# A change to a kernel

A Trainium2 kernel in raw Bass. Each change is traced through the code before it is run; then its result is given, and at the end why.

## The inputs

From the reference program:

~~~python
D_MODEL = 1024
BATCH = 1
SEQ = 256
DEPTH = 2
DEC_BATCH = 8
DEC_SEQ = 1
PAST_LEN = 2048
PAGE_SIZE = 128
MLA_HEADS = 4
QK_NOPE = 64
QK_ROPE = 32
QK_HEAD = QK_NOPE + QK_ROPE
V_HEAD = 128
Q_RANK = 384
KV_RANK = 256
ROPE_THETA = 10000.0
GLA_HEADS = 4
GLA_DK = 32
GLA_DV = 64
GLA_GATE_RANK = 16
GLA_TAU = 16.0
GLA_CHUNK = 64
POOL_WINDOWS = (2, 4, 8, 16)
POOL_GROUP = 64
POOL_WIDTH = POOL_GROUP * len(POOL_WINDOWS)
POOL_BUF = max(POOL_WINDOWS) - 1
MLA_OUT = MLA_HEADS * V_HEAD
GLA_OUT = GLA_HEADS * GLA_DV
D_MIX = MLA_OUT + GLA_OUT + POOL_WIDTH
IN_SIZES = (Q_RANK, KV_RANK, QK_ROPE, GLA_HEADS * GLA_DK, GLA_HEADS * GLA_DK, GLA_HEADS * GLA_DV, GLA_GATE_RANK, GLA_OUT, POOL_WIDTH)
D_IN = sum(IN_SIZES)
N_MEM = 256
XA_HEADS = 4
XA_HEAD = D_MODEL // XA_HEADS
D_FF = 4 * D_MODEL
Q_BLOCK = 128
EPS = 1e-6
kernel_name = 'hybrid_mla_gla_pool_decoder_step'
~~~

The reference program's inputs, by name, type and shape:

~~~text
x_prompt: float32 [1, 256, 1024]
x_sample: float32 [8, 1, 1024]
mem_prompt: float32 [1, 256, 1024]
cache_mla_latent: float32 [160, 2, 128, 256]
cache_mla_krope: float32 [160, 2, 128, 32]
state_gla: float32 [8, 2, 4, 32, 64]
state_pool: float32 [8, 2, 15, 256]
cache_mem_k: float32 [8, 2, 256, 4, 256]
cache_mem_v: float32 [8, 2, 256, 4, 256]
page_table: int32 [8, 16]
norm_mix: float32 [2, 1024]
w_in: float32 [2, 1024, 1712]
g_q_lat: float32 [2, 384]
w_uq: float32 [2, 384, 4, 96]
g_kv_lat: float32 [2, 256]
w_uk: float32 [2, 256, 4, 64]
w_uv: float32 [2, 256, 4, 128]
g_qk_q: float32 [2, 96]
g_qk_k: float32 [2, 96]
w_gate_up: float32 [2, 16, 128]
b_gate: float32 [2, 128]
g_gla_out: float32 [2, 64]
w_pool: float32 [2, 4, 64, 64]
pool_scale: float32 [2, 256]
w_out: float32 [2, 1024, 1024]
norm_xa: float32 [2, 1024]
norm_mem: float32 [2, 1024]
w_xq: float32 [2, 1024, 1024]
w_xk: float32 [2, 1024, 1024]
w_xv: float32 [2, 1024, 1024]
g_xq: float32 [2, 256]
g_xk: float32 [2, 256]
w_xo: float32 [2, 1024, 1024]
norm_mlp: float32 [2, 1024]
w_ff1: float32 [2, 1024, 4096]
w_ff2: float32 [2, 4096, 1024]
~~~

## The kernel

This version passes the check below. Parts that the changes do not touch are left out, as marked.

~~~python
import concourse.bass as bass
from concourse import mybir
from contextlib import ExitStack
FP32, F32R = mybir.dt.float32, mybir.dt.float32r
ALU = mybir.AluOpType
ACT = mybir.ActivationFunctionType
AXX = mybir.AxisListType.X
DEPTH, D, P = 2, 1024, 128
KD = D // P
TP, B = 256, 8
T = TP + B
H = 4
NOPE, ROPE = 64, 32
QK = NOPE + ROPE
PG, PAGES = 128, 16
# ... lines 16 to 22 left out
UNIT = 2048
# ... lines 24 to 30 left out
CQ, CKV, KR, GQ, GK, GV, GLOW, GR, UU, NZ = 0, 3, 5, 6, 7, 8, 5, 10, 12, 14
IN_TILES = NZ // 2
G_MIX, G_XA, G_MLP, G_MEM, G_QL, G_KV, G_Q, G_K, G_KR4, B_GATE, G_GLA, G_POOL, G_XQ, G_XK, NG = \
    0, 8, 16, 24, 32, 35, 37, 38, 39, 40, 41, 42, 44, 46, 48
M_UQ, M_UK, M_UV, M_UKT, M_GATE, M_POOL, NMAT = 0, 1152, 1664, 2688, 3712, 3840, 4096
# ... lines 36 to 56 left out
SIGNALS = dict(
# ... lines 58 to 60 left out
    gate_soft=0, gate_exp=0, soft_exp=0, dec_exp=0, x_exp=0, xs_exp=0,
# ... lines 62 to 65 left out
    gate_in=0, gate_la=0, gate_dec=0, qbd_ready=0, att_ready=0, gvs_ready=0, gst_ready=0, gla_state=0, gla_raw=0, mix_side=0,
# ... lines 67 to 79 left out
def decoder(nc, units, xt, memt, pages, table, gains, mats, consts, gstate, pstate, pstate_nat,
            o_y, o_lat, o_kr, o_glap, o_glas, o_u, o_pool, o_mk, o_mv, gvs):
    ctx = ExitStack()
    with ctx:
# ... lines 84 to 94 left out
        sq, sq_r = twin("sq", [P, KD, T])
# ... lines 96 to 101 left out
        mat = sb("mat", [P, NMAT])
        con = sb("con", [P, NC])
        gall = sb("gall", [P, DEPTH, NG])
        gain = sb("gain", [P, NG])
        ones = sb("ones", [P, P])
        latT, latT_r = twin("latT", [P, PAGES, 256])
        big, big_r = twin("big", [P, 2 * PAGES * 288])
# ... lines 109 to 131 left out
        sprod = sb("sprod", [QK, H, B])
        gqk = sb("gqk", [P, 4])
        ptab = sb("ptab", [1, B * PAGES], mybir.dt.int32)
        nmx = sb("nmx", [P, H, 2])
        psum_p = sb("psum_p", [P, H, 2])
        bl = sb("bl", [P, 4])
# ... lines 138 to 143 left out
        def within(t, at, *shape):
            names = "abc"[:len(shape)]
            n = 1
            for k in shape:
                n *= k
            v = t[:, at:at + n]
            return v.rearrange(f"p ({' '.join(names)}) -> p {' '.join(names)}", **dict(zip(names, shape)))
        sq_f, qkA_f, qkB_f, xg_f, mix_f, z_f = (v[:, :, :].rearrange("p k t -> p (k t)") for v in (sq, qkA, qkB, xg, mix, z))
        latT_f = latT[:, :, :].rearrange("p g c -> p (g c)")
        lat = within(big, 0, 2, PAGES, 288)
        ring_f = ring[:, :, :].rearrange("p s n -> p (s n)")
        raw, normed, att, gvn, S, kendn, vb, qbd = (within(ring_f, 0, 6, TP), within(ring_f, 1536, 6, TP), within(ring_f, 3072, 4, 256),
                                                    within(ring_f, 4096, 4, 256), within(ring_f, 5120, 4, 256),
                                                    within(ring_f, 6144, 4, P), within(ring_f, 6656, B, 64), within(ring_f, 7168, 4, TP))
        pT = within(ring_f, 0, 4, 384)
        pooled, gst = within(y, 2 * T, 2, T), within(tmp, 2 * T, B, 64)
        kmT, vm = within(latT_f, 0, 8, NM), within(latT_f, 2048, 2, D)
        kraw = within(qkA_f, 0, 8, NM)
        vp = within(m, 0, 2, 512)
        o4 = within(qkB_f, 1024, 256)
        krQ = within(qkA_f, 1216, PAGES, ROPE)
        ssm = tmp[:, 512:512 + NM]
        sS, squares = within(xg_f, 0, 4, 384), within(xg_f, 0, 6, TP)
        psq = [qkA_f[:, 0:512], qkA_f[:, 512:1024], qkB_f[:, 1536:2048]]
        krS, krC = within(qkB_f, 0, 4, PG), within(qkB_f, 512, 4, PG)
        wa, wb = within(mix_f, 0, 2, 400), within(mix_f, 4 * T, 2, 400)
# ... lines 170 to 172 left out
        of_sample = tuple(m[:, c:c + 64] for c in (592, 528, 656))
        of_decode = tuple(qkA_f[:, c:c + 64] for c in (1088, 1024, 1152))
        s_sq5 = of_sample[2][:, 0:5 * B].rearrange("p (k b) -> p k b", b=B)
        s_raw, s_sq, s_norm, s_cos, s_rot = (within(m, c, 2, H * B)[0:QK] for c in (720, 784, 848, 912, 976))
        q_sin, q_swap = s_raw[:, 0, :], s_raw[:, 1, :]
        xS, xP = within(qkA_f, 0, 4, 2, NM), within(sq_f, 0, 4, 2, NM)
        hot = within(xg_f, 0, 2, B * H, B * H)
        hot_diag = [within(xg_f, 0, 2, (B * H) ** 2)[:, :, 32 * h::P + 1] for h in range(H)]
        xsS, xsP, xsO = m[:, 0:NM], y[:, 0:NM], tmp[:, 0:NM]
        mg = xg
        L_BC, L_EB, L_ENB, L_EKE, L_QD, L_KD, L_KE, L_A = range(8)
        L_SOFT = L_KE
        ident, swap, swap4, b64, rep = (con[:, c:c + P] for c in (C_ID, C_SWAP, C_SWAP4, C_B64, C_REP))
        hm = con[:, C_HM:C_HM + 4]
        band = [con[:, C_BAND + 96 - 32 * h:C_BAND + 224 - 32 * h] for h in range(H)]
        pick = [ident[:, 32 * h:32 * h + 1].broadcast_to([P, P]) for h in range(H)]
        turns = con[:, C_COS:C_COS + 2 * T].rearrange("p (n t) -> p n t", n=2)
        cosP, sinP = turns[:, 0, 0:TP], turns[:, 1, 0:TP]
        cos_s, sin_s = turns[0:QK, 0, TP:TP + 1], turns[0:QK, 1, TP:TP + 1]
        gates = sq
        w_uq = within(mat, M_UQ, 3, H, QK)
        w_uk, w_uv, w_ukt, w_pool = (within(mat, c, n, k) for c, n, k in
                                     ((M_UK, 2, 256), (M_UV, 2, 512), (M_UKT, 4, 256), (M_POOL, 2, P)))
        latT_rf, qkB_rf, sq_rf = (v[:, :, :].rearrange("p k t -> p (k t)") for v in (latT_r, qkB_r, sq_r))
        hi_mix = [within(big_r, UNIT * s, UNIT) for s in range(SLOTS)]
        wide = [within(big, UNIT * s, UNIT) for s in range(SLOTS)]
        wide_v = wide[0:2] + [within(mat, UNIT * s, UNIT) for s in range(2)]
        hi_mk = [within(sq_rf, 0, UNIT), hi_mix[1], within(latT_rf, 0, UNIT), within(latT_rf, UNIT, UNIT)]
        z_rf = z_r.rearrange("p k t -> p (k t)")
        mix_rf = mix_r.rearrange("p k t -> p (k t)")
        hi_a, hi_b = within(qkB_rf, 0, UNIT), within(mix_rf, 0, UNIT)
# ... lines 204 to 210 stand in the diff
        hi_ff, lo_ff = within(big_r, 0, 32, T), area_r
        hid = within(y, 0, 4, T)
        sems = {name: sem(name) for name in SIGNALS}
        dve_step, act_step, pool_step = sem("dve_step"), sem("act_own"), sem("pool_step")
        unit_in = [sem(f"unit_in{s}") for s in range(SLOTS)]
        wide_in = [sem(f"wide_in{s}") for s in range(SLOTS)]
        mat_in = [sem(f"mat_in{s}") for s in range(2)]
        lt_in = [sem(f"lt_in{g}") for g in range(4)]
        lat_in = [sem(f"lat_in{s}") for s in range(2)]
        half_in, x_in = sem("half_in"), [sem(f"x_in{a}") for a in range(2)]
# ... lines 221 to 223 left out
        passed = {e: sem(f"passed_{e}") for e in ("pool", "sp", "pe", "dve", "act")}
        stored, copied, gvs_out, gvs_in, tab_in = (sem(n) for n in ("stored", "copied", "gvs_out", "gvs_in", "tab_in"))
        block = ctx.enter_context(nc.Block())
        def page_numbers(engine, first):
            return nc.values_load_multi_w_load_instructions(
                ptab[0:1, bass.ds(first, PAGES)], engines=(engine,), min_val=0, max_val=pages.shape[0] // DEPTH - 1,
                skip_runtime_bounds_check_because="a page's number names a page of the pool, and the DMA checks its bounds itself")[1]
        @block.sync
        def _(sp):
            at = Counts(sems, SIGNALS)
            for l in range(DEPTH):
                def load_units(n, first, slot=0):
                    for i in range(n):
                        s = (slot + i) % SLOTS
                        sp.wait_ge(sems["unit_used"], at["unit_used"].free())
                        sp.dma_start(ring[:, s, :], units[bass.ds(l * UNITS + first + i, 1), :, :]
                                     .rearrange("a p n -> p (a n)")).then_inc(unit_in[s], 16)
                def load_memory(part, first):
                    for b in range(B - 2) if part else KEYS_LOADED:
# ... lines 243 to 245 left out
                        if part:
                            sp.wait_ge(sems["wide_used"], at["wide_used"].next())
                        sp.dma_start(wide[b - SLOTS], units[bass.ds(l * UNITS + first + b, 1), :, :]
                                     .rearrange("a p n -> p (a n)")).then_inc(wide_in[b - SLOTS], 16)
                if l == 0:
                    at["unit_used"].free()
                    first = units[0:1, :, :].rearrange("a p n -> p (a n)")
                    sp.dma_start(ring[:, 0, 0:HALF], first[:, 0:HALF]).then_inc(half_in, 16)
                    for a in range(2):
                        sp.dma_start(xT[:, 4 * a:4 * a + 4, :], xt[:, 4 * a:4 * a + 4, :]).then_inc(x_in[a], 16)
                    sp.dma_start(ring[:, 0, HALF:UNIT], first[:, HALF:UNIT]).then_inc(unit_in[0], 16)
                    load_units(IN_TILES - 1, 1, 1)
                else:
                    load_units(IN_TILES, 0)
                sp.wait_ge(sems["unit_used"], at["unit_used"].free())
                sp.sem_inc(unit_in[IN_TILES % SLOTS], 16)
                sp.wait_ge(tab_in, 16)
                sp.sem_inc(passed["sp"], 1)
                for b in range(B):
                    at_page = page_numbers(mybir.EngineType.SP, b * PAGES)
                    for pg in range(PAGES):
                        src = pages[bass.ds(at_page[pg] * DEPTH + l, 1), :, :].rearrange("a p n -> p (a n)")
                        if pg % 2 == 0:
                            sp.wait_ge(sems["pair_ready"], at["pair_ready"].free())
                        sp.dma_start(latT[:, pg, :], src[:, 0:256]).then_inc(lt_in[pg // 4], 16)
                        if b == B - 1 and pg == 7:
                            sp.wait_ge(sems["soft_t"], l + 1)
# ... lines 273 to 278 stand in the diff
                load_memory(0, before_xk)
                for s in (2, 3):
                    sp.dma_start(wide_v[s], units[bass.ds(l * UNITS + before_xk + U_XK + SLOTS + s, 1), :, :]
                                 .rearrange("a p n -> p (a n)")).then_inc(mat_in[s - 2], 16)
                load_memory(1, before_xk + U_XK)
                load_units(U_XO + U_FF1 + U_FF2, before_xk + U_XK + U_XV)
                at["wide_used"].next(SLOTS + 2)
            sp.wait_ge(sems["x_new"], 3 * DEPTH + 1)
            sp.dma_start(o_y, xT[:, :, :]).then_inc(y_out, 16)
            sp.wait_ge(y_out, 16)
        @block.gpsimd
        def _(pool):
            at = Counts(sems, SIGNALS)
            steps = [0]
            def wait_ge(semaphore, value):
                pool.wait_ge(semaphore, value)
                pool.sem_inc(passed["pool"], 1)
            def step(ins):
                ins.then_inc(pool_step, 1)
                steps[0] += 1
                wait_ge(pool_step, at_step(steps[0]))
            at_step = lambda n: n
            step(pool.memset(ones[:, :], 1.0))
# ... lines 302 to 309 left out
            for l in range(DEPTH):
                steps[0] = 0
                at_step = lambda n: STEP0 + l * POOL_STEPS + n
                def load(at_page, s, pgs):
                    for pg in pgs:
                        pool.dma_start(lat[:, s, pg, :], pages[bass.ds(at_page[pg] * DEPTH + l, 1), :, 256:544]
                                       .rearrange("a p n -> p (a n)")).then_inc(lat_in[s], 16)
                wait_ge(sems["x_new"], 3 * l + 1)
                pool.dma_start(mat[:, :], mats[bass.ds(l, 1), :, :].rearrange("a p n -> p (a n)")).then_inc(layer_in, 16)
# ... lines 319 to 326 left out
                wait_ge(sems["z_ready"], NZ * l + 8)
                load(at_page, 0, range(PAGES))
                wait_ge(sems["gvs_ready"], l + 1)
                pool.dma_start(gvs, gvs_n).then_inc(gvs_out, 16)
                wait_ge(sems["z_ready"], NZ * l + NZ)
# ... lines 332 to 354 left out
                pool.sem_inc(sems["pooled_ready"], 1)
# ... lines 356 to 367 left out
                pool.sem_inc(sems["km_sum"], 1)
                for h in range(H - 1):
                    wait_ge(sems["xq_sq"], H * l + h + 1)
                    step(pool.tensor_tensor(sq[:, 2 * h, :], sq[:, 2 * h, :], sq[:, 2 * h + 1, :], ALU.add))
                    pool.sem_inc(sems["xq_sum"], 1)
# ... lines 373 to 375 left out
        def _(act):
# ... lines 377 to 382 left out
            def step(ins):
                ins.then_inc(act_step, 1)
                act.wait_ge(act_step, own.next())
# ... lines 386 to 389 left out
            def d_power(of, rows, cols):
                act.wait_ge(sems["d_moment"], at["d_moment"].next())
                out, mean = of[0][0:rows, 0:cols], of[1][0:rows, 0:cols]
                step(f(out, mean, ACT.Ln))
                f(out, out, ACT.Exp, scale=-0.5).then_inc(sems["d_root"], 1)
            def split_units(n, his):
                for _ in range(n):
# ... lines 397 to 399 left out
                    f(his[s], ring[:, s, :], ACT.Copy).then_inc(sems["unit_hi"], 1)
            def split_operand(hi, x, g=None):
                for k in range(KD):
                    kw = {} if g is None else dict(scale=gain[:, g + k:g + k + 1])
                    f(hi[:, k, :], x[:, k, :], ACT.Copy, **kw).then_inc(sems["op_hi"], 1)
            def x_high(k, g):
                act.wait_ge(sems["x_part"], at["x_part"].free())
                f(hi_x[:, k, :], xT[:, k, :], ACT.Copy, scale=gain[:, g + k:g + k + 1]).then_inc(sems["op_hi"], 1)
# ... lines 408 to 414 left out
            act.sem_inc(sems["pair_sq"], 2)
            for l in range(DEPTH):
                if l == 0:
                    act.wait_ge(half_in, 16)
                    f(hi_in[0][:, 0:HALF], ring[:, 0, 0:HALF], ACT.Copy).then_inc(sems["half_hi"], 1)
# ... lines 420 to 426 left out
                    f(hi_in[0][:, HALF:UNIT], ring[:, 0, HALF:UNIT], ACT.Copy).then_inc(sems["unit_hi"], 1)
                    split_units(1, hi_in)
                    for k in range(KD):
                        x_square(k)
                    split_units(1, hi_in)
                power(P, T)
                split_units(2 if l else 1, hi_in)
                split_units(2, hi_in2)
                act.wait_ge(sems["z_ready"], NZ * l + 5)
                f(s_sq5, z[:, 0:5, TP:T], ACT.Square).then_inc(sems["s_lat_sq"], 1)
                split_units(1, hi_in2)
                d_power(of_sample, P, 2 * B)
# ... lines 439 to 450 stand in the diff
                for c in range(4):
                    f(gates[:, L_EKE, 64 * c:64 * c + 64], gates[:, L_BC, 64 * c:64 * c + 64], ACT.Exp, bias=bl[:, c:c + 1], scale=-1 / 16)
                f(ea[:, :], gates[:, L_A, TP:T], ACT.Exp, scale=1 / 16).then_inc(sems["gate_exp"], 1)
                act.wait_ge(sems["z_ready"], NZ * l + NZ)
                f(squares[:, 0:5, :], z[:, 0:5, 0:TP], ACT.Square).then_inc(sems["lat_sq"], 1)
                def fill(b, n):
                    if b == 0 and n == 0:
                        act.wait_ge(sems["gate_dec"], l + 1)
                        for h in range(H):
                            last = f(qbd[:, h, :], gates[:, L_QD, 0:TP], ACT.Copy, scale=hm[:, h:h + 1])
                        last.then_inc(sems["qbd_ready"], 1)
# ... lines 462 to 464 left out
                    elif part == 4:
                        act.wait_ge(sems["lat_ready"], l + 1)
                        act.dma_start(o_lat[bass.ds(l, 1), :, :, :].rearrange("a p c t -> (a p) c t"), z[:, CKV:CKV + 2, :]).then_inc(stored, 16)
                        act.dma_start(o_kr[bass.ds(l, 1), :, :].rearrange("a p t -> (a p) t"), z[NOPE:QK, KR, :]).then_inc(stored, 16)
                        act.dma_start(o_u[bass.ds(l, 1), :, :, :].rearrange("a p c t -> (a p) c t"), z[:, UU:UU + 2, :]).then_inc(stored, 16)
                    elif part == 10:
                        act.wait_ge(sems["gla_raw"], l + 1)
                        f(sq[:, 0:2, :], z[:, GV:GV + 2, :], ACT.Square).then_inc(sems["gla_sq"], 1)
# ... lines 473 to 482 left out
                    elif part == 31:
                        act.wait_ge(sems["soft_in"], l + 1)
                        for h in range(H):
                            for a, (c0, c1) in enumerate(((0, P), (P, 384))):
                                last = f(sS[:, h, c0:c1], sS[:, h, c0:c1], ACT.Exp, bias=nmx[:, h, a:a + 1],
                                         scale=QK ** -0.5, accum_out=psum_p[:, h, a:a + 1])
                        last.then_inc(sems["soft_exp"], 1)
                def keys(b, mem=False):
                    for pair in range(PAGES // 2):
# ... lines 492 to 497 left out
                        if b and pair == 1:
                            d_power(of_decode, P, 64)
                        if b and pair == 3:
                            exp(b - 1)
                        if mem and pair == 2:
                            act.wait_ge(mg_in, 16 * (l + 1))
                            act.wait_ge(stored, 16 * (STORES * l + 5))
                            act.sem_inc(passed["act"], 1)
                            if l == 0:
                                f(sq[:, :, 0:NM], mg[:, :, 0:NM], ACT.Square).then_inc(sems["mem_sq"], 1)
                        if mem and pair in (2, 3, 4):
                            for k in ((0, 1, 2), (3, 4), (5, 6, 7))[pair - 2]:
                                f(hi_mem[:, k, :], mg[:, k, 0:NM], ACT.Copy, scale=gain[:, G_MEM + k:G_MEM + k + 1]).then_inc(sems["op_hi"], 1)
# ... lines 511 to 519 left out
                        if pair == 3:
                            if b == 0:
                                act.wait_ge(gvs_out, 16 * (l + 1))
                            act.wait_ge(lat_in[b % 2], 16 * PAGES * (l * (B // 2) + b // 2 + 1))
# ... lines 524 to 526 left out
                def exp(b):
                    act.wait_ge(sems["dec_in"], at["dec_in"].next())
                    f(p_new[:, H * b:H * b + H], scw[:, PAGES, :], ACT.Exp, scale=QK ** -0.5)
                    f(pr[:, :, PR0:PR0 + H], scw[:, 0:PAGES, :], ACT.Exp, scale=QK ** -0.5).then_inc(sems["dec_exp"], 1)
# ... lines 531 to 613 left out
        def _(dve):
# ... lines 615 to 617 left out
            def step(ins):
                ins.then_inc(dve_step, 1)
                dve.wait_ge(dve_step, own.next())
            def wait(name):
                dve.wait_ge(sems[name], at[name].next())
            def tell(name):
                dve.sem_inc(sems[name], 1)
            def tile():
                wait("tile_ready")
                return ps[:, at["tile_ready"].slot, :]
            def freed(ins):
                ins.then_inc(sems["tile_free"], 1)
                dve.wait_ge(sems["tile_free"], at["tile_free"].next())
# ... lines 631 to 644 left out
            def split_unit(his):
                wait("unit_hi")
                s = at["unit_hi"].slot
                v.tensor_tensor(ring_r[:, s, :], ring[:, s, :], his[s].bitcast(FP32), ALU.subtract).then_inc(sems["unit_lo"], 1)
# ... lines 649 to 657 left out
            def x_low(k, g):
                wait("op_hi")
                v.scalar_tensor_tensor(xg_r[:, k, :], xT[:, k, :], gain[:, g + k:g + k + 1], hi_x[:, k, :].bitcast(FP32),
                                       ALU.mult, ALU.subtract).then_inc(sems["op_lo"], 1)
            def x_sum(k):
                wait("x_sq")
                if k:
                    step(v.tensor_tensor(rB[:, :], x_sqs[0] if k == 1 else rB[:, :], x_sqs[k % 4], ALU.add))
                    dve.sem_inc(sems["sq_used"], 2 if k == 1 else 1)
# ... lines 667 to 689 left out
            def gains_of(layer):
                step(v.tensor_copy(gain[:, :], gall[:, bass.ds(layer, 1), :].rearrange("p a n -> p (a n)")))
# ... lines 692 to 698 left out
            dve.sem_inc(sems["tile_free"], 4)
            dve.sem_inc(sems["pair_sc"], 2)
            dve.sem_inc(sems["pair_sum"], 3)
            dve.sem_inc(sems["lat_used"], 2)
            dve.sem_inc(sems["x_new"], 1)
            dve.sem_inc(sems["x_part"], 8)
            dve.sem_inc(sems["sq_used"], 4)
            for l in range(DEPTH):
                if l == 0:
                    gains_of(0)
                    wait("half_hi")
                    v.tensor_tensor(ring_r[:, 0, 0:HALF], ring[:, 0, 0:HALF], hi_in[0][:, 0:HALF].bitcast(FP32),
                                    ALU.subtract).then_inc(sems["half_lo"], 1)
# ... lines 712 to 714 left out
                    v.tensor_tensor(ring_r[:, 0, HALF:UNIT], ring[:, 0, HALF:UNIT], hi_in[0][:, HALF:UNIT].bitcast(FP32),
                                    ALU.subtract).then_inc(sems["unit_lo"], 1)
                    split_unit(hi_in)
                    for k in range(KD):
                        x_sum(k)
                    split_unit(hi_in)
# ... lines 721 to 727 left out
                for i in range(NZ):
                    if i % 2 == 0 and i // 2 < IN_TILES - 2 and (l or i):
                        split_unit(hi_in if i < 4 else hi_in2)
                    freed(v.tensor_tensor(z[:, i, :], tile()[:, 0:T], rB[:, :], ALU.mult))
                    tell("z_ready")
                    if i == 5 and l == 0:
                        dve.wait_ge(con_in, 16)
                        freed(v.tensor_copy(turns[:, :, 0:TP], tile().rearrange("p (n t) -> p n t", n=2)))
                        step(v.tensor_reduce(sel[:, :], ident.rearrange("p (q r) -> p r q", q=4), AXX, ALU.add))
                    elif i == 7:
                        t = tile()
                        step(v.tensor_scalar(of_sample[1][:, 0:B], t[:, 0:B], 1 / 384, EPS, ALU.mult, ALU.add))
                        step(v.tensor_scalar(of_sample[1][:, B:2 * B], t[:, B:2 * B], 1 / 256, EPS, ALU.mult, ALU.add))
                        tell("d_moment")
                        freed(v.tensor_copy(gqk[:, :], t[:, 16:20]))
                    elif i == 8:
                        d_newton(of_sample, P, 2 * B)
                        for k in range(5):
                            c0 = 0 if k < 3 else B
                            step(v.scalar_tensor_tensor(z[:, k, TP:T], z[:, k, TP:T], gain[:, G_QL + k:G_QL + k + 1],
                                                        of_sample[0][:, c0:c0 + B], ALU.mult, ALU.mult))
                        tell("s_lat")
                    elif i == 9:
                        dve.wait_ge(layer_in, 64 * (l + 1))
                        for s in range(2):
                            step(v.tensor_copy(wuq_b[:, s, :, 0:256], w_uk))
                        step(v.tensor_copy(s_raw[NOPE:QK, 1, :].rearrange("p (h b) -> p h b", b=B),
                                           z[NOPE:QK, KR, TP:T].unsqueeze(1).broadcast_to([ROPE, H, B])))
                        t = tile()
# ... lines 757 to 768 stand in the diff
                                                        of_sample[0][0:QK, 32 * j:32 * j + 32], ALU.mult, ALU.mult))
# ... lines 770 to 783 stand in the diff
                        step(v.tensor_scalar(qg[:, :, :], s_rot[0:NOPE, 0, :].rearrange("p (h b) -> p h b", b=B),
                                             gain[0:NOPE, G_K:G_K + 1], None, ALU.mult))
                        step(v.tensor_tensor(sprod[:, :, :], s_rot[:, 0, :].rearrange("p (h b) -> p h b", b=B),
                                             s_rot[:, 1, :].rearrange("p (h b) -> p h b", b=B), ALU.mult))
                        tell("s_ready")
                        freed(v.tensor_copy(gvs_n, tile()[0:B, 0:256]))
                        tell("gvs_ready")
                at["unit_hi"].skip()
                freed(v.tensor_copy(qt[:, :, :, :], tile()[:, 0:64].rearrange("p (c h b) -> p c b h", c=2, h=H)))
                key_queries(0)
                key_queries(1)
# ... lines 795 to 805 left out
                eye = ident[0:B, 0:B].unsqueeze(2).broadcast_to([B, B, H])
                step(v.tensor_tensor(snew[0:B, :, :], t[0:B, 0:32].rearrange("p (h b) -> p b h", h=H), eye, ALU.mult))
                step(v.tensor_scalar(tmp[0:B, 0:B], ident[0:B, 0:B], -1.0, -NEG, ALU.add, ALU.mult))
# ... lines 809 to 811 left out
                step(v.tensor_tensor(gates[:, L_KE, 0:TP], z[:, GK, 0:TP], gates[:, L_EKE, 0:TP], ALU.mult))
                step(v.scalar_tensor_tensor(gates[:, L_QD, 0:TP], z[:, GQ, 0:TP], 32 ** -0.5, gates[:, L_EB, 0:TP], ALU.mult, ALU.mult))
                step(v.tensor_tensor(gates[:, L_KD, 0:TP], z[:, GK, 0:TP], gates[:, L_ENB, 0:TP], ALU.mult))
                tell("gate_dec")
                def state(cs):
                    t = tile()
                    bm = con[:, C_BM:C_BM + 256]
                    for c in cs:
# ... lines 820 to 822 left out
                        elif c % 2:
                            freed(v.scalar_tensor_tensor(S[:, c, :], S[:, c - 1, :], gates[:, L_EB, 64 * c + 63:64 * c + 64], upd, ALU.mult, ALU.add))
                        else:
                            step(v.scalar_tensor_tensor(S[:, c, :], S[:, c - 1, :], gates[:, L_EB, 64 * c + 63:64 * c + 64], upd, ALU.mult, ALU.add))
# ... lines 827 to 832 left out
                def fill(b, n):
# ... lines 834 to 849 left out
                    elif part == 4:
                        local(1)
                        tell("att_ready")
                        for k in range(5):
                            c0 = 0 if k < 3 else TP
                            step(v.scalar_tensor_tensor(z[:, k, 0:TP], z[:, k, 0:TP], gain[:, G_QL + k:G_QL + k + 1], y[:, c0:c0 + TP],
# ... lines 856 to 956 left out
                def scores(b):
# ... lines 958 to 964 left out
                    dve.wait_ge(sems["pair_sc"], at["pair_sc"].next(PAGES // 2))
# ... lines 966 to 991 left out
                def mem_low(ks):
                    for k in ks:
                        wait("op_hi")
                        v.scalar_tensor_tensor(mg_r[:, k, :], mg[:, k, 0:NM], gain[:, G_MEM + k:G_MEM + k + 1], hi_mem[:, k, :].bitcast(FP32),
                                               ALU.mult, ALU.subtract).then_inc(sems["op_lo"], 1)
# ... lines 997 to 1041 left out
                for b in range(B):
                    if b == last:
                        dve.wait_ge(stored, 16 * (STORES * l + 5))
                        dve.sem_inc(passed["dve"], 1)
# ... lines 1046 to 1131 left out
                def low_part(k, c0, c1):
                    wait("op_hi")
                    v.tensor_tensor(mix_r[:, k, c0:c1], mix[:, k, c0:c1], hi_out[:, k, c0:c1].bitcast(FP32),
                                    ALU.subtract).then_inc(sems["op_lo"], 1)
# ... lines 1136 to 1169 left out
                v.tensor_tensor(mix_r[:, :, TP:T], mix[:, :, TP:T], hi_out[:, :, TP:T].bitcast(FP32), ALU.subtract).then_inc(sems["op_lo"], 1)
# ... lines 1171 to 1182 left out
                dve.sem_inc(passed["dve"], 1)
                def low(t):
                    wait("ff_hi")
                    v.tensor_tensor(lo_ff[:, t, :], hid[:, t % 4, :], hi_ff[:, t, :].bitcast(FP32),
                                    ALU.subtract).then_inc(sems["ff_done"], 1)
# ... lines 1188 to 1196 left out
                for k in range(KD):
                    for _ in range(2 if k < 6 else 1):
                        split_unit(hi_mlp)
                    if k == KD - 1 and l < DEPTH - 1:
                        split_unit(hi_in)
                        split_unit(hi_in)
# ... lines 1203 to 1213 left out
        def _(pe):
            at = Counts(sems, SIGNALS)
            mm = nc.tensor.matmul
            def wait(name):
                pe.wait_ge(sems[name], at[name].next())
            def bank():
                pe.wait_ge(sems["tile_free"], at["tile_free"].free())
                return ps[:, at["tile_free"].slot, :]
            owed = []
            def settle():
                while owed:
                    n, name = owed.pop()
                    pe.wait_ge(sems["tile_ready"], n)
                    pe.sem_inc(sems[name], 1)
            def ready(ins, unit=False, of="unit_used"):
                ins.then_inc(sems["tile_ready"], 1)
                settle()
                n = at["tile_ready"].next()
                if unit:
                    owed.append((n, of))
# ... lines 1234 to 1247 left out
            def split_unit(his, pattern, low="unit_lo", **dims):
# ... lines 1249 to 1251 left out
                return [v.rearrange(pattern, **dims) for v in (his[s], ring_r[:, s, :])]
            def split_product(out, a, b, operand_new=False, first=True, last=True):
                for k in range(KD):
# ... lines 1255 to 1257 left out
                    for n, (i, j) in enumerate(((0, 0), (0, 1), (1, 0))):
                        ins = mm(out, a(i, k), b(j, k), start=first and k + n == 0, stop=last and k == KD - 1 and n == 2)
# ... lines 1260 to 1262 left out
            def product(out, pairs):
                for i, (a, b) in enumerate(pairs):
                    ins = mm(out, a, b, start=i == 0, stop=i == len(pairs) - 1)
                return ins
            def head_sums(cols):
                return product(ps[:, 5, 0:cols], [(band[h], sq[:, 2 * h, 0:cols]) for h in range(H)])
            def head_roots(cols):
                wait("head_root")
                for h in range(H):
                    ready(product(bank()[:, 0:cols], [(pick[h], y[:, 0:cols])]))
# ... lines 1273 to 1279 stand in the diff
                    u = split_unit(his if i < SLOTS or late is None else late, "p (a k n) -> p a k n",
                                   "half_lo" if by_half else "unit_lo", a=2, k=KD)
# ... lines 1282 to 1287 stand in the diff
                    if between:
                        between(i)
            pe.wait_ge(pool_step, 1)
            pe.sem_inc(sems["unit_used"], SLOTS)
            pe.sem_inc(sems["pair_ready"], PAGES // 2)
            for l in range(DEPTH):
                def sample(i):
                    if i == 2 and l == 0:
                        pe.wait_ge(con_in, 16)
                        ready(mm(bank(), rep[0:QK, :], turns[0:QK, :, 0:TP], start=True, stop=True))
                    elif i == 3:
                        wait("s_lat_sq")
                        t = bank()
                        product(t[:, 0:B], [(ones[:, :], s_sq5[:, k, :]) for k in range(3)])
                        product(t[:, B:2 * B], [(ones[:, :], s_sq5[:, k, :]) for k in range(3, 5)])
                        for j in range(2):
                            mm(t[64 * j:64 * j + 64, 16:18], ident[:, 0:NOPE], gain[:, G_Q:G_Q + 2], start=True, stop=True)
                        ready(mm(t[:, 18:20], rep[0:QK, :], gain[0:QK, G_Q:G_Q + 2], start=True, stop=True))
                    elif i == 4:
                        pe.wait_ge(layer_in, 64 * (l + 1))
                        wait("s_lat")
                        t = bank()
                        pe.sem_inc(passed["pe"], 1)
                        for h in range(H):
                            product(t[0:QK, B * h:B * h + B], [(w_uq[:, c, h, :], z[:, CQ + c, TP:T]) for c in range(3)])
                        for h in range(H):
# ... lines 1314 to 1333 stand in the diff
                t = bank()
                for c in range(2):
                    for h in range(H):
                        o = (c * H + h) * B
                        ins = mm(t[:, o:o + B], w_ukt[0:NOPE, h, P * c:P * c + P], qg[:, h, :], start=True, stop=True)
                ready(ins)
                t = bank()
                mm(t[:, 0:32], rep[0:QK, :], s_rot[:, 0, :], start=True, stop=True)
                ready(mm(t[:, 32:64], rep[0:QK, :], q_swap, start=True, stop=True))
                t = bank()
                mm(t[0:B, 0:32], ones[0:QK, 0:B], sprod[:, :, :], start=True, stop=True)
                for c in range(2):
                    ins = nc.tensor.transpose(t[0:B, 64 + P * c:64 + P * c + P], z[:, CKV + c, TP:T], ident)
                ready(ins)
                def gla_out(gla_t, k):
                    for c in range(4):
                        o = k * TP + 64 * c
                        if c:
                            mm(gla_t[:, o:o + 64], S[:, c - 1, P * k:P * k + P], gates[:, L_QD, 64 * c:64 * c + 64], start=True, stop=True)
                        for j in range(2):
                            h = 2 * k + j
                            ins = mm(gla_t[64 * j:64 * j + 64, o:o + 64], gvn[0:64, c, 64 * h:64 * h + 64], att[0:64, c, 64 * h:64 * h + 64],
                                     start=c == 0, stop=True, skip_group_check=True)
                    return ins
                def local(a):
                    t = bank()
                    for c in range(2):
                        o = 64 * (2 * a + c)
                        ins = mm(t[0:64, 256 * c:256 * c + 256], gates[:, L_KD, o:o + 64], qbd[:, :, o:o + 64], start=True, stop=True)
                    ready(ins)
                def update(a):
                    t = bank()
                    for c in range(2):
                        ins = mm(t[:, 256 * c:256 * c + 256], kendn[0:64, 2 * a + c, :], gvn[0:64, 2 * a + c, :], start=True, stop=True)
                    ready(ins)
                halves = []
                def fill(b, n):
                    part = part_of(b, n, 0)
                    if part == 0:
                        wait("lat_sq")
                        t = bank()
                        product(t[:, 0:TP], [(ones[:, :], squares[:, k, :]) for k in range(3)])
                        ready(product(t[:, TP:2 * TP], [(ones[:, :], squares[:, k, :]) for k in range(3, 5)]))
                    elif part == 1:
                        wait("gate_dec")
                        t = bank()
                        pe.sem_inc(passed["pe"], 1)
                        for c in range(4):
                            ins = nc.tensor.transpose(t[0:64, c * P:c * P + P], gates[:, L_KE, 64 * c:64 * c + 64], ident)
                        ready(ins)
                    elif part == 2:
                        for a in range(2):
                            t = bank()
                            pe.sem_inc(passed["pe"], 1)
                            for c in range(2):
                                for k in range(2):
                                    o = c * 256 + k * P
                                    ins = nc.tensor.transpose(t[0:64, o:o + P], z[:, GV + k, (2 * a + c) * 64:(2 * a + c) * 64 + 64], ident)
# ... lines 1392 to 1512 left out
                def values(b):
                    wait("dec_exp")
                    pe.wait_ge(lat_in[b % 2], 16 * PAGES * (l * (B // 2) + b // 2 + 1))
                    t = bank()
                    pe.sem_inc(passed["pe"], 1)
# ... lines 1518 to 1540 left out
                def keys(b, mem=False):
                    wait("seq_in")
                    for n in range(PAGES // 2):
# ... lines 1544 to 1546 left out
                        if n == 5:
                            wait("kr_sq")
                            t = bank()
                            pe.sem_inc(passed["pe"], 1)
# ... lines 1551 to 1663 left out
                pe.sem_inc(passed["pe"], 1)
# ... lines 1665 to 1684 left out
                pe.sem_inc(sems["wide_used"], 1)
# ... lines 1686 to 1689 left out
                pe.sem_inc(passed["pe"], 1)
# ... lines 1691 to 1828 left out
~~~

## The check

Each version is built for the chip and then run in the instruction-level simulator with its race detector on. The run must end, and the outputs must be finite and agree with the reference within bounds. A version can fail by a data race, a semaphore race, a deadlock, NaN or inf, wrong values, a read of memory that it has not written, or a refusal by the build. The simulator fills memory that was never written with NaN and refuses most reads of bytes that still belong to an earlier tile. The race detector takes semaphore waits and drains, with what follows from them, as order. Queue order serves between TensorE's matmuls and transposes, except in the row-tile case below; on another engine it does not order a compute instruction's write after an earlier compute instruction's read, whatever the distance. It also counts as data races, when nothing orders them, two engines on one PSUM bank and 32-partition quadrant, reads included; two matmuls from different row tiles of one tiling mode into one bank and quadrant; and two Pool instructions in which different Q7 cores both read or both write the same 16 partitions, the cores being counted from each operand's start partition. A wait on an engine's compute instruction covers its earlier compute instructions. Most reads of SBUF or PSUM bytes last written under another tensor's name are refused, padding included.

## Change 1, to the kernel above

~~~diff
--- before.py
+++ after.py
@@ -204,7 +204,7 @@
         hi_in = [within(latT_rf, 0, UNIT), within(latT_rf, UNIT, UNIT), hi_a, hi_b]
         hi_xq = [hi_mix[0], hi_mix[1], hi_a, hi_b]
         hi_xo = [within(latT_rf, 0, UNIT), within(z_rf, 0, UNIT), hi_mix[0], hi_mix[1]]
-        hi_in2 = [within(big_r, 4608, UNIT), within(sq_rf, 0, UNIT), hi_a, hi_b]
+        hi_in2 = [within(big_r, 4608, UNIT), within(big_r, 4608 + UNIT, UNIT), hi_a, hi_b]
         hi_mlp = [within(latT_rf, 0, UNIT), within(latT_rf, UNIT, UNIT), within(qkB_rf, 0, UNIT), within(sq_rf, 0, UNIT)]
         hi_x, hi_out, hi_mem = qkA_r, qkB_r, z_r[:, 0:KD, 0:NM]
         mg_r = xg_r[:, :, 0:NM]
@@ -273,6 +273,8 @@
                             sp.dma_start(mg[:, :, 0:NM], memt).then_inc(mg_in, 16)
                 sp.wait_ge(sems["mix_heads"], l + 1)
                 sp.wait_ge(stored, 16 * (STORES * l + 5))
+                sp.sem_inc(passed["sp"], 1)
+                sp.wait_ge(lat_in[(B - 1) % 2], 16 * PAGES * (l * (B // 2) + (B - 1) // 2 + 1))
                 sp.sem_inc(passed["sp"], 1)
                 before_xk = U_IN + U_MK + U_MV + U_OUT + U_XQ
                 load_units(before_xk - U_IN, U_IN)
@@ -439,12 +441,12 @@
                 at["unit_used"].next()
                 act.wait_ge(sems["s_raw"], l + 1)
                 f(s_sq, s_raw, ACT.Square).then_inc(sems["s_sq"], 1)
-                d_power(of_sample, QK, 2 * H * B)
                 act.wait_ge(sems["gate_in"], l + 1)
                 soft = gates[:, L_SOFT, :]
                 step(f(soft, gates[:, L_A, :], ACT.Abs))
                 step(f(soft, soft, ACT.Exp, scale=-1.0))
                 f(soft, soft, ACT.Ln, bias=1.0).then_inc(sems["gate_soft"], 1)
+                d_power(of_sample, QK, 2 * H * B)
                 act.wait_ge(sems["gate_la"], l + 1)
                 f(gates[:, L_EB, 0:TP], gates[:, L_BC, 0:TP], ACT.Exp, scale=1 / 16)
                 f(gates[:, L_ENB, 0:TP], gates[:, L_BC, 0:TP], ACT.Exp, scale=-1 / 16)
@@ -757,12 +759,19 @@
                         step(v.tensor_copy(s_raw[:, 0, :], t[0:QK, 0:32]))
                         freed(v.tensor_copy(s_raw[0:NOPE, 1, :], t[0:NOPE, 32:64]))
                         tell("s_raw")
+                        freed(v.tensor_scalar(gates[:, L_A, :], tile()[:, 0:T], gain[:, B_GATE:B_GATE + 1], None, ALU.add))
+                        tell("gate_in")
+                    elif i == 10:
+                        wait("gate_soft")
+                        step(v.scalar_tensor_tensor(gates[:, L_A, :], gates[:, L_A, :], 0.0, gates[:, L_SOFT, :], ALU.min, ALU.subtract))
+                        for c in range(4):
+                            step(v.tensor_tensor_scan(gates[:, L_BC, 64 * c:64 * c + 64], ones[:, 0:64], gates[:, L_A, 64 * c:64 * c + 64],
+                                                      0.0, ALU.mult, ALU.add))
+                        step(v.tensor_scalar(bl[:, :], gates[:, L_BC, 63:256:64], 1 / 16, None, ALU.mult))
+                        tell("gate_la")
                     elif i == 11:
                         freed(v.tensor_scalar(of_sample[1][0:QK, :], tile()[0:QK, 0:64], 1 / QK, EPS, ALU.mult, ALU.add))
                         tell("d_moment")
-                        freed(v.tensor_scalar(gates[:, L_A, :], tile()[:, 0:T], gain[:, B_GATE:B_GATE + 1], None, ALU.add))
-                        tell("gate_in")
-                    elif i == 12:
                         d_newton(of_sample, QK, 64)
                         for j, g in enumerate((G_Q, G_K)):
                             step(v.scalar_tensor_tensor(s_norm[:, j, :], s_raw[:, j, :], gain[0:QK, g:g + 1],
@@ -770,14 +779,7 @@
                         tell("s_norm")
                         step(v.tensor_scalar(s_cos, s_norm, cos_s, None, ALU.mult))
                         step(v.tensor_scalar(q_sin, s_norm[:, 0, :], sin_s, None, ALU.mult))
-                        wait("gate_soft")
-                        step(v.scalar_tensor_tensor(gates[:, L_A, :], gates[:, L_A, :], 0.0, gates[:, L_SOFT, :], ALU.min, ALU.subtract))
-                        for c in range(4):
-                            step(v.tensor_tensor_scan(gates[:, L_BC, 64 * c:64 * c + 64], ones[:, 0:64], gates[:, L_A, 64 * c:64 * c + 64],
-                                                      0.0, ALU.mult, ALU.add))
-                        step(v.tensor_scalar(bl[:, :], gates[:, L_BC, 63:256:64], 1 / 16, None, ALU.mult))
-                        tell("gate_la")
-                    elif i == 13:
+                    elif i == 12:
                         t = tile()[0:QK, 0:64]
                         step(v.scalar_tensor_tensor(s_rot, t.rearrange("p (n c) -> p n c", n=2), sin_s, s_cos, ALU.mult, ALU.add))
                         freed(v.scalar_tensor_tensor(q_swap, t[:, 0:32], cos_s, q_sin, ALU.mult, ALU.subtract))
@@ -1273,7 +1275,7 @@
             def mean_x():
                 wait("ssum_ready")
                 product(ps[:, 4, 0:T], [(ones[:, :], rB[:, :])]).then_inc(sems["mean_ready"], 1)
-            def normed_projection(n_units, his, tiles_last=2, late=None, between=None, halves=False):
+            def normed_projection(n_units, his, tiles_last=2, late=None, between=None, halves=False, before_last=None):
                 for i in range(n_units):
                     tiles = tiles_last if i == n_units - 1 else 2
                     by_half = halves and i == 0
@@ -1282,6 +1284,8 @@
                     for a in range(tiles):
                         if by_half and a == 1:
                             wait("unit_lo")
+                        if before_last and (i, a) == (n_units - 1, 1):
+                            before_last()
                         ready(tiles_of(u, (hi_x, xg_r), a, T, i == 0 and a == 0), a == tiles - 1)
                         if (i, a) == ((1, 0) if halves else (0, 0)):
                             mean_x()
@@ -1314,20 +1318,20 @@
                             ins = product(t[0:NOPE, 32 + B * h:32 + B * h + B],
                                           [(w_uk[:, c, h * NOPE:h * NOPE + NOPE], z[:, CKV + c, TP:T]) for c in range(2)])
                         ready(ins)
+                        pe.wait_ge(sems["z_ready"], NZ * l + 6)
+                        ready(product(bank()[:, 0:T], [(mat[0:16, M_GATE:M_GATE + P], z[0:16, GLOW, :])]))
                     elif i == 5:
                         wait("s_sq")
                         ready(mm(bank()[0:QK, 0:64], ones[0:QK, 0:QK], s_sq, start=True, stop=True))
-                        pe.wait_ge(sems["z_ready"], NZ * l + 6)
-                        ready(product(bank()[:, 0:T], [(mat[0:16, M_GATE:M_GATE + P], z[0:16, GLOW, :])]))
-                    elif i == 6:
-                        wait("s_norm")
-                        ready(mm(bank()[0:QK, 0:64], swap[0:QK, 0:QK], s_norm, start=True, stop=True))
-                        t = bank()
-                        pe.sem_inc(passed["pe"], 1)
-                        for k in range(2):
-                            ins = nc.tensor.transpose(t[0:B, k * P:k * P + P], z[:, GV + k, TP:T], ident)
-                        ready(ins)
-                normed_projection(IN_TILES, hi_in, 2, hi_in2, sample, l == 0)
+                def turn_samples():
+                    wait("s_norm")
+                    ready(mm(bank()[0:QK, 0:64], swap[0:QK, 0:QK], s_norm, start=True, stop=True))
+                    t = bank()
+                    pe.sem_inc(passed["pe"], 1)
+                    for k in range(2):
+                        ins = nc.tensor.transpose(t[0:B, k * P:k * P + P], z[:, GV + k, TP:T], ident)
+                    ready(ins)
+                normed_projection(IN_TILES, hi_in, 2, hi_in2, sample, l == 0, turn_samples)
                 owed.append((at["tile_ready"].next(0), "unit_used"))
                 at["unit_used"].next()
                 wait("s_ready")
~~~

### Trace

1. Hunks in order.
 - `hi_in2[1]`: from `sq_rf` 0..2048 to `big_r` 6656..8704.
 - SP: an added wait on `lat_in[1]` and a `passed["sp"]` increment.
 - ACT: second `d_power` moves behind the softplus.
 - DVE: gate tile to i=9, gate scan to i=10, `d_newton`/`s_norm` to i=11, rotation and `gvs_n` from i=13 to i=12.
 - PE: `before_last` hook; gate matmul to `sample(4)`; `sample(6)` becomes `turn_samples`, run between z12 and z13.

2. Space and name of the new operand. `big` holds 2·16·288 = 9216 columns, and 8704 fits. ACT writes `his[s]` through `big_r`, DVE reads it with `bitcast(FP32)`, and PE reads `his[s]`. All three use one name. `hi_in2[0]` ends at 4608+2048 = 6656, exactly where the new one begins.

3. Who else writes 6656..8704? Lat slot 0 is columns 0..4608, loaded after `z_ready >= NZ*l+8`, so it is disjoint. Lat slot 1 is 4608..9216 and overlaps. The printed Pool code loads only slot 0 before `wait_ge(sems["z_ready"], NZ * l + NZ)`. Unit 5 is last read by PE for z11, and the count 14 comes from DVE after z13. The slot 1 load itself lies in left-out lines (332 to 354 or others). Columns 4608..6656 were already under the same restriction, but the upper pages' load is not visible. This stays open on unseen lines only.

4. Layer 1: `hi_ff` uses `big_r` 0..8448. ACT's unit 5 write comes after `power(P, T)`, which needs the new x and thus the finished second MLP product. Columns 8448..8704 were last lat slot 1 data of layer 0, consumed before the attention outputs. Later lat DMAs write slot 1 whole under `big` before reads. No stale name is seen.

5. `sq` as gates. L_A is 7·264 = 1848..2112, which overlapped the old `hi_in2[1]`. Does an early write at i=9 hit a unit 5 operand? Not any more, because unit 5 is in `big_r`. `hi_in` uses latT, qkB and mix. `hi_mlp[3]` in `sq_rf` belongs to the previous layer's MLP, whose PE reads precede z9 in TensorE order, and the gate tile's `tile_ready` wait covers them. In layer 1 each gate row is rewritten before it is read: L_A over all 264 columns, L_SOFT likewise, L_BC over 0..255 and read over 0:TP.

6. Tile order, layer 0. PE: z0..z5, turns, z6, z7, sample moments, z8, z9, s_raw tile, gate tile, z10, z11, s_sq moment, z12, swap, transpose, z13. DVE: i=0..5 and turns; i=6, 7 and moments; i=8; i=9 with s_raw `t` then the gate; i=10; i=11 with one moment tile; i=12 with `t` then `gvs_n`; i=13. The lists match. Layer 1 differs only by the turns tile, absent on both sides. The number of tiles per layer is unchanged, so the slots agree afterwards.

7. Is there a cycle of waits? PE in `sample(4)` waits for `z_ready >= NZ*l+6`; it has already waited for `s_lat`, told at i=8, so that is met. DVE at i=10 waits for `gate_soft`, and ACT needs `s_raw` then `gate_in`, both told at i=9. DVE at i=11 needs z11 and the s_sq tile; PE's `s_sq` wait is served by ACT before `gate_in`. DVE tells `d_moment`; ACT's `d_power` follows `gate_soft`, and ACT's wait for `gate_la` (told at i=10) comes after. `d_root` returns, then `s_norm` is told at i=11. PE waits for `s_norm` before z13, and DVE needs neither z12 nor z13 to tell it. Every wait points backward.

8. Does d_power still pair its signals? First d_moment is at i=7 and second at i=11; ACT runs the P-row `d_power` first and the QK-row one second. The sequence is kept.

9. `owed`. Formerly unit 6's entry was settled by the swap tile's `ready`. Now `ready(z13, True)` leaves (n, "unit_used"), then `owed.append((at["tile_ready"].next(0), "unit_used"))` adds a second with the same n. `settle` loops `while owed`, so the next `ready` pops both and makes two increments, as many as before. In between PE waits for `s_ready`, told at i=12, and for a free bank. DVE reaches both without `unit_used`. SP's wait for its dummy eighth unit needs only unit 3. ACT's `at["unit_used"].next()` is bookkeeping. No hang.

10. Gate matmul operands: `mat` at M_GATE is covered by `layer_in >= 64*(l+1)` earlier in `sample(4)`, and `z[0:16, GLOW]` by z_ready 6. `w_uk` and the gate use different banks from `bank()`. The M_GATE product is 128 rows by 264 columns, below 512.

11. What is written while unit 6's a=1 product still runs? It reads ring slot 2, `qkB` (`hi_a`), `hi_x` and `xg_r`. DVE at i=12 writes `s_rot` and `q_swap` in `m`, `sprod`, `qg` and `gvs_n`. `sprod` is its own tensor and `m` is not an operand. The definitions of `qg` and `gvs_n` are left out. ACT's `squares` in `xg` still waits for z_ready 14. `EB`/`ENB` go to `sq`, which no projection operand uses now.

12. SP's new wait: lat_in[1] is raised for b = 1, 3, 5, 7, 16 pages of 16 each, 1024 per layer. The value is 256·(4l+4) = 1024(l+1), the full count, the form of wait the Trainium skill's DMA page asks for. Layer 1's increments follow Pool's `x_new` wait, which needs weights SP loads after this wait, so no later increment can meet it. Pool's b=7 load needs nothing SP does afterwards. `passed` separates it from the `stored` wait.

13. Gvs: Pool waits for `gvs_ready` then z_ready 14; both still come, the former earlier. PE transposes read `z[:, GV + k, TP:T]` (8, 9), ready long before z12; the `s_norm` wait covers them.

14. Weighing: tile order, wait graph, counts and names close. The riskiest access is the new ACT write to `big_r` 6656..8704 against the slot 1 page load; the printed `wait_ge(sems["z_ready"], NZ * l + NZ)` is the line that should close it. The placement of `gvs_n` is the remaining unseen point. The forecast is a pass, with a data race as the leftover risk.

Verdict before the run: it passes the check (chance of passing: 79 in 100).

### Result

The version passed the check. It also gave the right result on a Trainium2 chip.

## Why change 1 passed

A near version failed with a data race:

~~~text
RaceCondition: Single-core race (core 0)
READ(sq_r) without proper synchronization with prior op WRITE(sq) which is Activation instruction #34, but this READ is only synchronized with Activation instructions through #30.
Prior Instruction I-6524 : ACT Activation wait:S[act_own]>=4 out=[dt.float32@sq_set+1584:[[2112, 128], [1, 264]]] in=[dt.float32@sq_set+1584:[[2112, 128], [1, 264]], 1, 1, 0] func=ActivationFunctionType.Ln  update:S[gate_soft]++1
[cut]
~~~

From that version to this one:

~~~diff
--- before.py
+++ after.py
@@ -205,5 +205,5 @@
         hi_xq = [hi_mix[0], hi_mix[1], hi_a, hi_b]
         hi_xo = [within(latT_rf, 0, UNIT), within(z_rf, 0, UNIT), hi_mix[0], hi_mix[1]]
-        hi_in2 = [within(big_r, 4608, UNIT), within(sq_rf, 0, UNIT), hi_a, hi_b]
+        hi_in2 = [within(big_r, 4608, UNIT), within(big_r, 4608 + UNIT, UNIT), hi_a, hi_b]
         hi_mlp = [within(latT_rf, 0, UNIT), within(latT_rf, UNIT, UNIT), within(qkB_rf, 0, UNIT), within(sq_rf, 0, UNIT)]
         hi_x, hi_out, hi_mem = qkA_r, qkB_r, z_r[:, 0:KD, 0:NM]
~~~

The weakest point is the gate chain, which now starts before z10 and z11. DVE writes `L_A` and tells `gate_in` at `i == 9`. ACT then reads `L_A` and writes `L_SOFT`, and after `gate_la` it writes the rows `L_EB`, `L_ENB` and `L_EKE` of `sq`. After `gate_in` PE can still have unit 5 (z10, z11) to multiply, and its high part is `hi_in2[1]`.

In the near version that was `within(sq_rf, 0, UNIT)`, columns 0..2048. The message's prior op is the softplus `Ln` on `sq_set+1584`, 264 wide: `L_SOFT`, row 6, columns 1584..1848, inside those weights. The unordered `READ(sq_r)` is not named further. It is likely PE's z10 or z11 product, since DVE splits unit 5 by `i == 6`.

The only differing line moves `hi_in2[1]` to `within(big_r, 4608 + UNIT, UNIT)`, columns 6656..8704 of 9216, so no gate row touches it.

In the passing kernel before the change, `gate_in` was told at `i == 11`, after DVE had taken z11's tile. PE had therefore finished unit 5 before ACT's softplus. The deciding rule, from the check's text and the message: a write and a read of the same bytes on two engines need a semaphore order. The code supplies the overlap.

The trace in hindsight. The forecast was right. Step 5 decided it: it saw that the early gate rows met the old `hi_in2[1]` and that the operand had left `sq`. It named `L_A` (1848..2112), which also overlaps; the message names `L_SOFT` (1584..1848), a row the step mentions only for layer 1 coverage. Recounts agree: 4608+2048 = 6656, 8704 below 9216, and 4·16·16 = 1024 per layer on `lat_in[1]`. Steps 3, 4 and 11 rest partly on left-out lines: the slot 1 load, the body of `power`, and the definitions of `qg` and `gvs_n`. The pass settles the slot 1 load and `gvs_n` for the race detector; the chip gave the right result in its own run.

To carry over. When a stage that writes a shared buffer is moved ahead of products, list every operand view aliased onto that buffer and check that each one's last TensorE read is still waited for, or that the view has moved elsewhere.
